# A change to a kernel

A Trainium2 kernel in raw Bass for eight cores. Each change is traced through the code before it is run; then its result is given, and at the end why.

## The inputs

From the reference program:

~~~python
D_MODEL = 1024
BATCH = 32
SEQ = 256
DEPTH = 1
DEC_BATCH = 4
DEC_SEQ = 1024
PAST_LEN = 256
GRID_W = 64
MLA_HEADS = 8
QK_NOPE = 64
QK_ROPE = 32
V_HEAD = 64
Q_LORA = 256
KV_LORA = 128
MLA_WIDTH = MLA_HEADS * V_HEAD
SGU_HEADS = 8
SGU_WIDTH = D_MODEL - MLA_WIDTH
SGU_HEAD_DIM = SGU_WIDTH // SGU_HEADS
CHUNK = 128
D_FF = 4 * D_MODEL
IN_WIDTH = Q_LORA + KV_LORA + QK_ROPE + 2 * SGU_WIDTH
AXIS_PAIRS = QK_ROPE // 4
ROPE_BASE = 10000.0
EPS = 1e-6
Q_BLOCK = 128
N_MOD = 6
ATTN_SCALE = (QK_NOPE + QK_ROPE) ** -0.5
def setup_inputs(seed: int = 0) -> dict:
    key = jax.random.key(seed)
    ks = jax.random.split(key, 24)
    n = lambda k, s, sc: jax.random.normal(k, s, jnp.float32) * sc
    L = DEPTH
    return {
        'x_prompt': n(ks[0], (BATCH, SEQ, D_MODEL), 1.0),
        'x_sample': n(ks[1], (DEC_BATCH, DEC_SEQ, D_MODEL), 1.0),
        'cache_ckv': n(ks[2], (DEC_BATCH, DEPTH, PAST_LEN, KV_LORA), 1.0),
        'cache_krope': n(ks[3], (DEC_BATCH, DEPTH, PAST_LEN, QK_ROPE), 1.0),
        'c': n(ks[4], (DEC_BATCH, D_MODEL), 1.0),
        'c_ctx': n(ks[5], (D_MODEL,), 1.0),
        'w_mod': n(ks[6], (L, D_MODEL, N_MOD * D_MODEL), 0.5 * D_MODEL ** -0.5),
        'b_mod': n(ks[7], (L, N_MOD * D_MODEL), 0.02),
        'g_attn_pre': 1.0 + n(ks[8], (L, D_MODEL), 0.05),
        'g_attn_post': 1.0 + n(ks[9], (L, D_MODEL), 0.05),
        'w_in': n(ks[10], (L, D_MODEL, IN_WIDTH), D_MODEL ** -0.5),
        'g_q': 1.0 + n(ks[11], (L, Q_LORA), 0.05),
        'w_uq': n(ks[12], (L, Q_LORA, MLA_HEADS * (QK_NOPE + QK_ROPE)), Q_LORA ** -0.5),
        'g_kv': 1.0 + n(ks[13], (L, KV_LORA), 0.05),
        'w_ukv': n(ks[14], (L, KV_LORA, MLA_HEADS * (QK_NOPE + V_HEAD)), KV_LORA ** -0.5),
        'w_sgu': n(ks[15], (L, SGU_HEADS, CHUNK, CHUNK), CHUNK ** -0.5),
        'b_sgu': 1.0 + n(ks[16], (L, SGU_HEADS, CHUNK), 0.02),
        'g_sgu': 1.0 + n(ks[17], (L, SGU_WIDTH), 0.05),
        'beta_sgu': n(ks[18], (L, SGU_WIDTH), 0.02),
        'w_o': n(ks[19], (L, D_MODEL, D_MODEL), D_MODEL ** -0.5),
        'g_ffn_pre': 1.0 + n(ks[20], (L, D_MODEL), 0.05),
        'g_ffn_post': 1.0 + n(ks[21], (L, D_MODEL), 0.05),
        'w_ff1': n(ks[22], (L, D_MODEL, D_FF), D_MODEL ** -0.5),
        'w_ff2': n(ks[23], (L, D_FF, D_MODEL), D_FF ** -0.5),
    }
~~~

## The kernel

This version passes the check below. Parts that the changes do not touch are left out, as marked.

~~~python
import contextlib
import itertools
import math
import numpy as np
import concourse.bass as bass
import concourse.mybir as mybir
from concourse.bass_utils import run_bass_kernel_spmd
F32 = mybir.dt.float32
BF16 = mybir.dt.bfloat16
I32 = mybir.dt.int32
AF = mybir.ActivationFunctionType
ALU = mybir.AluOpType
AX = mybir.AxisListType
D = 1024
# ... lines 15 to 21 left out
    def mark(self, key, by=1):
        self.value += by
        self.table[key] = self.value
        return self.sem
    def at(self, key):
        return self.sem, self.table.get(key, 1)
# ... lines 28 to 32 left out
        self.out_dve = out_dve
# ... lines 34 to 43 left out
def build_program(tables):
# ... lines 45 to 50 left out
    def sig(name):
        return Signal(stack.enter_context(nc.semaphore(name)), tables.setdefault(name, {}))
# ... lines 53 to 86 left out
    S = [bank("pair%d" % i, 2 * i, 2) for i in range(2)]
    Q = {i: bank("bank%d" % i, i, 1) for i in range(4, 8)}
    F = [bank("ff%d" % i, i, 1) for i in range(4)]
# ... lines 90 to 104 left out
        at = const_at[0]
# ... lines 106 to 116 left out
    stat = small("stat", [128, 80], F32)
# ... lines 118 to 163 left out
    XF = {g: [put("F" if g == "S" else "J", 4 * t, "xf%s%d" % (g, t), [128, D], F32) for t in range(4)] for g in ("O", "S", "P0", "P1")}
    XNB = {g: put("U" if g == "S" else "K", 0, "xnb" + g, [128, 4, D], BF16) for g in ("O", "S", "P0", "P1")}
# ... lines 166 to 182 left out
    vn = put("R", 4, "vn", [128, 4, 512], BF16)
# ... lines 184 to 188 left out
    otmp = [put("U", 4 * i, "otmp%d" % i, [128, D], F32) for i in range(2)]
# ... lines 190 to 192 left out
    x1 = [put(r, kb, "x1_%d" % i, [128, D], F32) for i, (r, kb) in enumerate(X1_AT)] + XF["P1"]
# ... lines 194 to 217 left out
    w_u_in = sig("w_u_in")
    w_c_in = sig("w_c_in")
    w_sgu_in = sig("w_sgu_in")
    w_o_in = sig("w_o_in")
    ctx_in = sig("ctx_in")
    xf_in = [sig("xf%d_in" % i) for i in range(8)]
    x1_in = [sig("x1_%d_in" % i) for i in range(12)]
    nckv_out = sig("nckv_out")
    nkr_out = sig("nkr_out")
    w1_in = [sig("w1_%d_in" % i) for i in range(8)]
    w2_in = [sig("w2_%d_in" % i) for i in range(8)]
    y_out = sig("y_out")
    silu_act = sig("silu_act")
    rope_act = sig("rope_act")
    stats_act = sig("stats_act")
    inv_dve = sig("inv_dve")
    prep_dve = sig("prep_dve")
    iota_pool = sig("iota_pool")
    rope_dve = sig("rope_dve")
    mod_dve = sig("mod_dve")
    xnb_dve = sig("xnb_dve")
    lat_dve = sig("lat_dve")
    kr_dve = sig("kr_dve")
    qT_dve = sig("qT_dve")
# ... lines 242 to 247 stand in the diff
    tail_act = sig("tail_act")
    tail_dve = sig("tail_dve")
    SRC = {"O": xs[512:1024, :], "S": xs[0:512, :], "P0": xp[0:512, :], "P1": xp[512:1024, :]}
    COND = {"O": 1, "S": 1, "P0": 0, "P1": 0}
    SLOT = {"S": 0, "P0": 4, "P1": 8}
    ROW0 = {"O": None, "S": None, "P0": 0, "P1": 512}
    ORDER = ["S", "O", "P0", "P1"]
    CAT = {"S": 0, "P0": 1, "P1": 0}
    KCOL = {"O": 768, "S": 256, "P0": 0, "P1": 0}
    VTILES = {"S": 10, "P0": 4, "P1": 4}
    q_, V_ = [("q", h) for h in range(8)], [("V", i) for i in range(10)]
    h_ = [("h", kc) for kc in range(8)]
    BESIDE = {"S": [[], [], [("ctx", 0)] + q_[0:2] + V_[0:1], q_[2:4] + V_[1:3], q_[4:6] + [("r", 0)] + V_[3:4], q_[6:8] + V_[4:5] + h_[0:2], [("r", 1)] + h_[2:5] + V_[5:6],
                    h_[5:8] + [("K", (0, 0)), ("K", (0, 512))] + [("lat", t) for t in range(4)]],
              "P0": [[], [], q_[0:2] + [("t", 3), ("K", (0, 0))], q_[2:4] + V_[0:1], q_[4:6] + [("K", (1, 0))], q_[6:8] + V_[1:2], [("K", (2, 0))] + V_[2:3], [("K", (3, 0))] + V_[3:4]]}
    BESIDE["P1"] = BESIDE["P0"]
    LATE_K = [(p, c0) for p in (1, 2, 3) for c0 in (0, 512, 768)]
    OTHER = [V_[6:8], V_[8:10], [("K", (0, 768))]]
    def width(g, c0):
        return 256 if g == "S" and c0 == 512 else 512
    def slots_of(g):
        at, n = {}, 0
        for piece in BESIDE[g]:
            for kind, i in piece:
                at[kind, i] = 4 + n % 4
                n += 2 if kind == "r" else 1
        for k in LATE_K:
            at.setdefault(("K", k), 6)
        if g == "S":
            at.update({V_[6]: 7, V_[7]: 6, V_[8]: 7, V_[9]: 6, ("K", (0, 768)): 7})
        return at
    BANK = {g: slots_of(g) for g in ("S", "P0", "P1")}
    def beside(g, kind, i):
        return Q[BANK[g][kind, i]]
    def second(g, i):
        return Q[4 + (BANK[g]["r", i] - 3) % 4]
    def mod_bank(j):
# ... lines 285 to 290 stand in the diff
    def full_before(g):
        return {"O": None, "S": None, "P0": "S", "P1": "P0"}[g]
    def steps_of(g):
        if g == "S":
            return [(0, 0), (0, 1), (0, 2), (1, 0), (1, 1), (1, 2), (0, 3), (0, 4), (1, 3), (1, 4)] + [(h, i) for h in range(2, 8) for i in range(5)]
        return [(h, 0) for h in range(8)]
    def last_of(g, h):
        return (h, 4) if g == "S" else (h, 0)
    def run(fills):
        for _ in fills:
            pass
    WEAVE = {"S": ["m", "x", "x", "x", "x", "mk", "ky", "ky", "my", "ys", "ms", "y", "tms", "kys", "m", "kf", "mk", "f", "m", "f", "m", "kf",
                   "tm", "kf", "m", "kf", "m", "f", "m", "f", "m", "f", "tm", "f", "m", "f", "f", "f", "", ""],
             "P0": ["oo", "offf", "offf", "tsffs", "sffs", "toff", "oo", "toof"],
             "P1": ["o", "o", "os", "tos", "os", "tops", "opp", "toopp"]}
    def weave(g, n, parts):
        for part in WEAVE[g][n]:
            next(parts[part], None)
    def side_banks():
        at = {}
        o = {g: [[("o", g, t, half)] for t in range(4) for half in range(2)] + [[]] for g in ("S", "P0")}
        contents = {"P0": {"o": o["S"], "f": [[("h", "P1", kc)] for kc in range(8)] + [[("lat", "P1", t)] for t in range(4)] + [[]]},
                    "P1": {"o": o["P0"], "p": [[]] + [[("h2", 0, 2 * i), ("h2", 0, 2 * i + 1)] for i in range(4)]}}
        for g in ("P0", "P1"):
            contents[g]["s"] = [[("sgu", g, k)] for k in range(4)]
# ... lines 316 to 325 left out
    def bank_of(kind, g, *i):
        key = (kind, g) + i
        if key in SIDE:
            return SIDE[key]
        if kind == "o":
            return F[i[1]]
        if kind == "t" and i[0] == 3:
            return F[0] if g == "P1" else beside({"S": "P0", "P0": "P1"}[g], "t", 3)
        if kind == "h2":
            return F[i[0] % 2]
        if g == "O":
            return Q[BANK["S"][kind, i[0]]]
        return Q[7] if g == "P0" or kind in ("sgu", "t") else Q[4 + i[0] % 4]
# ... lines 339 to 346 left out
    def pe_program(pe):
# ... lines 348 to 374 left out
            for kc in range(8):
                mm = pe.matmul(b.ap, sT[:, 2 * kc + c:2 * kc + c + 1].to_broadcast([128, 128]), w[:, kc, :], start=kc == 0, stop=kc == 7)
            mm.then_inc(b.full.mark(("gate", j, c)))
        def mods():
            for j in range(4, 12):
                for i in range(2):
                    if (j // 2) % 3 == 2:
                        mod_gate(j, i)
                    else:
                        mod_columns(j, i)
                    yield
        for j in range(4):
            mod_columns(j, 0)
            mod_columns(j, 1)
        def context():
            b = beside("S", "ctx", 0)
            pe.wait_ge(*ctx_in.at("in"))
            pe.wait_ge(*const.at("ck_zero"))
            claim(b, "ctx")
            for t in range(2):
                pe.transpose(b.ap.bitcast(BF16)[:, t * 128:(t + 1) * 128], cc_ld[:, t, :], ident_bf[:, :])
            for t in range(2):
                mm = pe.transpose(b.ap.bitcast(BF16)[0:96, 512 + t * 128:512 + (t + 1) * 128], ck_ld[:, t, :], ident_bf[:, :])
            mm.then_inc(b.full.mark("ctx"))
# ... lines 399 to 405 stand in the diff
                    mm = pe.transpose(b.ap.bitcast(BF16)[:, t * 128:(t + 1) * 128], XNB[g][:, t, kc * 128:(kc + 1) * 128], ident_bf[:, :])
                mm.then_inc(b.full.mark(("h", g, kc)))
                yield
        def front_lat(g):
            pe.wait_ge(*w_lat_in.at("w"))
            pe.wait_ge(*bank_of("h", g, 6).out_act.at(("h", g, 6)))
            pe.wait_ge(*bank_of("h", g, 7).out_dve.at(("h", g, 7)))
            lo = 256 if g == "O" else 0
            hi = 448 if g in ("O", "S") else 416
            for t in range(4):
                b = bank_of("lat", g, t)
                claim(b, ("lat", g, t))
                for kc in range(8):
                    mm = pe.matmul(b.ap[:, lo:hi], HT[g][:, kc, t * 128:(t + 1) * 128], w_lat_bf[:, kc, lo:hi], start=kc == 0, stop=kc == 7)
                mm.then_inc(b.full.mark(("lat", g, t)))
                yield
        def front(g):
            yield from front_h(g)
            yield from front_lat(g)
            yield
        def latents(g):
            b = latent_bank(g)
            claim(b, ("ckvT", g))
            pe.wait_ge(*lat_dve.at((g, "ckvn")))
# ... lines 430 to 471 left out
        def turn(g, p):
            b = bank_of("t", g, p)
# ... lines 474 to 479 left out
        def projections(g):
            others_h, others_lat = front_h("O"), front_lat("O")
            for n in range(8):
# ... lines 483 to 498 left out
                for kind, k in BESIDE[g][n]:
# ... lines 500 to 528 left out
                    if kind == "t":
                        turn(full_before(g), 3)
# ... lines 531 to 533 left out
        def sgu(g):
            for k in range(4):
                b = bank_of("sgu", g, k)
                claim(b, ("sgu", g, k))
                if k == 0:
                    pe.wait_ge(*w_sgu_in.at("w"))
                    pe.wait_ge(*const.at("selb"))
                    pe.wait_ge(*ln_dve.at((g, 3, "vn")))
                pe.matmul(b.ap.rearrange("p (j n) -> p j n", j=4), selb[:, :], brow[:, k, :].unsqueeze(1).to_broadcast([2, 4, 128]), start=True, stop=True, skip_group_check=True)
                for j in range(4):
                    for i in range(2):
                        mm = pe.matmul(b.ap[i * 64:(i + 1) * 64, j * 128:(j + 1) * 128], vn[:, j, k * 128 + i * 64:k * 128 + (i + 1) * 64], w_sgu_bf[:, 2 * k + i, :],
# ... lines 546 to 548 left out
        def out_proj(g):
            for t in range(4):
                for half in range(2):
                    b = bank_of("o", g, t, half)
                    claim(b, ("o", g, t, half))
                    if t + half == 0:
                        pe.wait_ge(*w_o_in.at("w"))
                        pe.wait_ge(*bank_of("t", g, 3).out_act.at(("t", g, 3)))
                        pe.wait_ge(*bank_of("sgu", g, 3).out_dve.at(("sgu", g, 3)))
# ... lines 558 to 634 left out
        def prep_first():
            for kc in range(8):
                if kc % 2 == 0:
                    yield
                prep_tr(0, kc, bank_of("h2", 0, kc))
# ... lines 640 to 644 left out
        def ff1(sg, fc):
# ... lines 646 to 649 left out
            if fc == 0:
                pe.wait_ge(*bank_of("h2", sg, 6).out_act.at(("h2", sg, 6)))
                pe.wait_ge(*(bank_of("h2", sg, 7).out_act if sg else bank_of("h2", sg, 7).out_dve).at(("h2", sg, 7)))
# ... lines 653 to 685 left out
    def act_program(act):
        def ln_exp(dst, ss, n, key):
            act.activation(out=dst, in_=ss, func=AF.Ln, scale=1.0 / n, bias=eps_col[:, 0:1]).then_inc(stats_act.mark((key, "ln")))
            act.wait_ge(*stats_act.at((key, "ln")))
            act.activation(out=dst, in_=dst, func=AF.Exp, scale=-0.5).then_inc(stats_act.mark((key, "rstd")))
        def square(g, t):
            act.wait_ge(*xin(g, t))
            if t == 0 and before(g):
                act.wait_ge(*stats_act.at((("x", before(g)), "ln")))
                p = {"O": None, "P0": "O", "P1": "P0"}[g]
                if p:
                    act.wait_ge(*bank_of("h", p, 7).full.at(("h", p, 7)))
            act.activation(out=XNB[g][:, t, :], in_=XF[g][t][:, :], func=AF.Square, accum_out=stat[:, t:t + 1]).then_inc(stats_act.mark(("x", g, t)))
        def x_rstd(g):
            act.wait_ge(*stats_act.at(("x", g, 3)))
            if before(g):
                act.wait_ge(*xnb_dve.at((before(g), 3)))
            ln_exp(stat[:, 4:8], stat[:, 0:4], D, ("x", g))
# ... lines 704 to 720 left out
        def front_h(g):
            c = COND[g]
            for kc in range(8):
                if kc % 2 == 0:
                    b = bank_of("h", g, kc)
# ... lines 726 to 731 left out
        def copy_lat(g, tiles):
            for t in tiles:
                b = bank_of("lat", g, t)
# ... lines 735 to 739 left out
        def lat_rstd(g):
            act.wait_ge(*lat_dve.at((g, "ms")))
            if g == "O":
                ln_exp(stat[:, 76:80], stat[:, 72:76], 1.0, ("lat", g))
            else:
                ln_exp(stat[:, 16:24], stat[:, 8:16], 1.0, ("lat", g))
# ... lines 746 to 767 left out
        def turn(g, p):
            b = bank_of("t", g, p)
            act.wait_ge(*b.full.at(("t", g, p)))
            act.activation(out=catT[CAT[g]][:, p, :], in_=b.ap.bitcast(BF16)[:, 0:512], func=AF.Copy).then_inc(b.out_act.mark(("t", g, p)))
        def evac_beside(g, n):
            for kind, k in BESIDE[g][n]:
                b = beside(g, kind, k)
                if kind == "h":
                    next(others_h)
                if kind == "lat":
                    copy_lat("O", [k])
                if kind == "q" and k % 2 == 0:
                    m = 64 if g == "S" else 96
                    act.wait_ge(*b.full.at(("q", g, k)))
                    act.activation(out=qT[0:m, k, :], in_=b.ap[0:m, :], func=AF.Copy).then_inc(b.out_act.mark(("q", g, k)))
                if kind == "V" and (g == "S" or k % 2 == 1):
                    evac_V(g, k)
                if kind == "t":
                    turn(full_before(g), 3)
                if kind == "K":
                    evac_K(g, k)
        def projections(g):
            nxt = {"S": "O", "P0": "P1", "P1": None}[g]
            for n in range(8):
                i, b = n % 4, S[n % 2]
# ... lines 793 to 799 stand in the diff
                    if i == 0 and full_before(g):
                        act.wait_ge(*bank_of("sgu", full_before(g), 3).out_dve.at(("sgu", full_before(g), 3)))
                    act.activation(out=uT[:, i, :], in_=b.ap[:, 0:512], func=AF.Gelu_apprx_tanh).then_inc(b.out_act.mark(("u", g, i)))
                if n == 1:
                    act.wait_ge(*S[1].full.at(("cqnT", g)))
                    act.activation(out=cqnT[:, 1, :], in_=S[1].ap.bitcast(BF16)[:, 1024:1536], func=AF.Copy, scale=cols[:, 33:34]).then_inc(S[1].out_act.mark(("cqnT", g)))
                evac_beside(g, n)
                if n == 7:
                    act.wait_ge(*ln_dve.at((g, 3, "mv")))
                    act.activation(out=stat[:, 24:28], in_=stat[:, 29:36:2], func=AF.Ln, scale=1.0, bias=eps_col[:, 0:1]).then_inc(stats_act.mark(("v", g, "ln")))
                    act.wait_ge(*stats_act.at(("v", g, "ln")))
                    act.activation(out=stat[:, 24:28], in_=stat[:, 24:28], func=AF.Exp, scale=-0.5).then_inc(stats_act.mark(("v", g, "rstd")))
                if nxt == "P1" and n >= 4:
                    square(nxt, i)
                if nxt == "O" and n == 4:
                    for t in range(4):
                        square("O", t)
                    x_rstd("O")
            if nxt == "P1":
                x_rstd(nxt)
            if nxt == "O":
                lat_rstd("O")
        def other():
            yield
            for pieces in OTHER:
# ... lines 825 to 839 left out
                yield
        def ln_exp_o(g, t):
            o = 40 + 4 * (t % 2)
            act.wait_ge(*post_dve.at(("ss", g, t)))
            ln_exp(stat[:, o + 3:o + 4], stat[:, o + 2:o + 3], D, ("o", g, t))
        def out_proj(g):
            for t in range(4):
                o = 40 + 4 * (t % 2)
                for half in range(2):
                    b = bank_of("o", g, t, half)
                    act.wait_ge(*b.full.at(("o", g, t, half)))
                    if half == 0:
                        if t:
                            ln_exp_o(g, t - 1)
                        if t >= 2:
                            act.wait_ge(*post_dve.at(("ss", g, t - 2)))
                    act.activation(out=(junk3 if g == "P1" else junk)[:, half * 512:(half + 1) * 512], in_=b.ap, func=AF.Square, accum_out=stat[:, o + half:o + half + 1]).then_inc(
                        stats_act.mark(("o2", g, t, half)))
                    yield
            ln_exp_o(g, 3)
            yield
        def prep_stats(sg):
            for i in range(2):
                if sg:
                    act.wait_ge(*bank_of("h2", sg - 1, 7).full.at(("h2", sg - 1, 7)))
# ... lines 865 to 871 stand in the diff
                act.wait_ge(*tail_dve.at(("xn2", sg - 1, 1)))
            ln_exp(stat[:, 62:64], stat[:, 60:62], D, ("H", sg))
        def prep_tr(sg, kc, b):
            c = 1 if sg < 2 else 0
            act.wait_ge(*b.full.at(("h2", sg, kc)))
            if kc == 0 and sg >= 2:
                act.wait_ge(*tail_dve.at(("y", sg - 2, 3)))
            if kc == 0 and sg == 0:
                act.wait_ge(*nckv_out.at("P1"))
                act.wait_ge(*nkr_out.at("P1"))
            act.activation(out=h2T[sg % 2][:, kc, :], in_=b.ap.bitcast(BF16)[:, 0:256], func=AF.Identity, scale=modA[:, 1, kc, c:c + 1], bias=modB[:, 1, kc, c:c + 1]).then_inc(
                b.out_act.mark(("h2", sg, kc)))
        def prep_first():
            prep_stats(0)
            for kc in range(8):
                if kc % 2 == 0:
                    yield
                    prep_tr(0, kc, bank_of("h2", 0, kc))
        def turns(g):
            for p in range(3):
                turn(g, p)
                yield
        def attention(g):
            steps = steps_of(g)
            parts = {"S": {"t": turns(g), "m": mods(), "k": late_keys(g), "s": sgu(g), "f": front("P0"), "x": other(), "y": normalised("P0")}, "P0": {"t": turns(g), "o": out_proj("S"), "s": sgu(g), "f": front("P1")},
# ... lines 897 to 914 left out
        def tail_square(sg, b):
# ... lines 916 to 920 left out
            act.activation(out=junk2[:, :], in_=Q[4 + b].ap, func=AF.Square, accum_out=stat[:, 64 + b:65 + b]).then_inc(tail_act.mark((sg, b)))
        def tail_rstd(sg):
# ... lines 923 to 925 left out
            ln_exp(stat[:, 70:72], stat[:, 68:70], D, ("J", sg))
# ... lines 927 to 947 left out
    def dve_program(dve):
# ... lines 949 to 954 left out
        dve.scalar_tensor_tensor(out=cols[:, 50:66], in0=cols[:, 50:66], scalar=1.0, in1=cols[:, 0:16], op0=ALU.add, op1=ALU.mult)
        dve.scalar_tensor_tensor(out=cols[:, 82:98], in0=cols[:, 82:98], scalar=1.0, in1=cols[:, 16:32], op0=ALU.add, op1=ALU.mult).then_inc(prep_dve.mark("gain"))
# ... lines 957 to 974 left out
        def x_norm(g):
            for t in range(4):
                if t == 0:
                    dve.wait_ge(*stats_act.at((("x", g), "rstd")))
                dve.tensor_scalar(out=XNB[g][:, t, :], in0=XF[g][t][:, :], scalar1=stat[:, 4 + t:5 + t], scalar2=None, op0=ALU.mult).then_inc(xnb_dve.mark((g, t)))
        def positions():
            dve.wait_ge(*mt_in.at("m"))
            step(dve.tensor_scalar(out=tpos[:, 0:512], in0=tpos[:, 0:512], scalar1=mt[:, 0:1], scalar2=None, op0=ALU.add), "q_row")
            step(dve.tensor_tensor(out=tmpa[:, 0:512], in0=cpos[:, 0:512], in1=tpos[:, 0:512], op=ALU.subtract), "q_diff")
            step(dve.scalar_tensor_tensor(out=ang[:, 0:512], in0=tmpa[:, 0:512], scalar=pcol[:, 2:3], in1=tpos[:, 0:512], op0=ALU.mult, op1=ALU.add), "q_pos")
            dve.wait_ge(*rope_act.at("freq"))
            step(dve.tensor_scalar(out=ang[:, 0:512], in0=ang[:, 0:512], scalar1=pcol[:, 1:2], scalar2=None, op0=ALU.mult), "q_ang")
            step(dve.tensor_scalar(out=tpos[:, 512:640], in0=cpos[:, 512:640], scalar1=pcol[:, 4:5], scalar2=mt[:, 0:1], op0=ALU.add, op1=ALU.add), "k_row0")
            step(dve.tensor_scalar(out=tpos[:, 640:768], in0=cpos[:, 640:768], scalar1=pcol[:, 4:5], scalar2=mt[:, 1:2], op0=ALU.add, op1=ALU.add), "k_row1")
            step(dve.tensor_scalar(out=tmpa[:, 512:768], in0=tpos[:, 512:768], scalar1=-1.0, scalar2=pcol[:, 5:6], op0=ALU.mult, op1=ALU.add), "k_diff")
            step(dve.tensor_tensor(out=tmpa[:, 512:768], in0=tmpa[:, 512:768], in1=fax[:, :], op=ALU.mult), "k_axis")
            step(dve.tensor_tensor(out=tmpa[:, 512:768], in0=tmpa[:, 512:768], in1=tpos[:, 512:768], op=ALU.add), "k_pos")
            step(dve.tensor_tensor(out=ang[:, 512:768], in0=tmpa[:, 512:768], in1=ffr[:, :], op=ALU.mult), "k_ang")
        def angle(name, shift):
            step(dve.tensor_scalar(out=tmpa[:], in0=ang[:], scalar1=shift, scalar2=None, op0=ALU.add), (name, "shift"))
# ... lines 995 to 997 left out
            step(dve.scalar_tensor_tensor(out=tmpa[:], in0=m_[:], scalar=-2 * math.pi, in1=tmpa[:], op0=ALU.mult, op1=ALU.add), (name, "rest"))
            step(dve.tensor_scalar(out=m_[:], in0=tmpa[:], scalar1=math.pi, scalar2=-2 * math.pi, op0=ALU.is_gt, op1=ALU.mult), (name, "over"))
            step(dve.tensor_tensor(out=tmpa[:], in0=tmpa[:], in1=m_[:], op=ALU.add), (name, "down"))
            step(dve.tensor_scalar(out=m_[:], in0=tmpa[:], scalar1=-math.pi, scalar2=2 * math.pi, op0=ALU.is_lt, op1=ALU.mult), (name, "under"))
            step(dve.tensor_tensor(out=tmpa[:], in0=tmpa[:], in1=m_[:], op=ALU.add), (name, "wrap"))
        def mod_columns(j, i):
# ... lines 1004 to 1008 left out
            if vec == 0:
                dve.tensor_tensor(out=to, in0=b.ap[:, 4 * i:4 * i + 4], in1=bias, op=ALU.add).then_inc(b.out_dve.mark(("mod", j, i)))
            else:
# ... lines 1012 to 1015 left out
                dve.tensor_tensor(out=to, in0=to, in1=bias, op=ALU.add).then_inc(mod_dve.mark((j, i)))
        def mod_gate(j, c):
# ... lines 1018 to 1023 left out
            dve.tensor_tensor(out=G, in0=b.ap, in1=bm[half][:, :], op=ALU.add).then_inc(b.out_dve.mark(("gate", j, c)))
# ... lines 1025 to 1038 left out
        x_norm("S")
        dve.wait_ge(*rope_act.at("ST"))
        step(dve.tensor_scalar(out=pcol[:, 6:7], in0=pcol[:, 3:4], scalar1=2.0, scalar2=-1.0, op0=ALU.mult, op1=ALU.add), "p_sign")
# ... lines 1042 to 1052 left out
        def front_h(g):
            c = COND[g]
            for kc in range(8):
                if kc % 2 == 1:
                    b = bank_of("h", g, kc)
# ... lines 1058 to 1060 left out
                    dve.tensor_scalar(out=HT[g][:, kc, :], in0=b.ap.bitcast(BF16)[:, 0:512], scalar1=modA[:, 0, kc, c:c + 1], scalar2=modB[:, 0, kc, c:c + 1],
                                      op0=ALU.mult, op1=ALU.add).then_inc(b.out_dve.mark(("h", g, kc)))
                yield
        def front_lat(g):
# ... lines 1065 to 1068 left out
            for t in range(4):
                b = bank_of("lat", g, t)
                if t == 0 and g != "S":
                    dve.wait_ge(*lat_dve.at((full_before(g), "ms")))
                if g == "S":
                    dve.wait_ge(*b.out_act.at(("lat", g, t)))
                else:
                    dve.wait_ge(*b.full.at(("lat", g, t)))
                    if t == 0:
                        dve.wait_ge(*lat_dve.at((full_before(g), "cqn")))
# ... lines 1079 to 1088 left out
                if t == 3:
                    aggregate(3)
                    ms = stat[:, 8:16].rearrange("p (t k) -> p t k", k=2)
# ... lines 1092 to 1094 left out
                    dve.tensor_tensor(out=ms, in0=ms, in1=agg[:, :, :, 1], op=ALU.add).then_inc(lat_dve.mark((g, "ms")))
                yield
        def lat_stats_O():
            for t in range(4):
                dve.wait_ge(*bank_of("lat", "O", t).out_act.at(("lat", "O", t)))
# ... lines 1100 to 1105 left out
            dve.tensor_tensor(out=stat[:, 72:76], in0=agg_o[:, :, 0], in1=agg_o[:, :, 0], op=ALU.mult).then_inc(lat_dve.mark(("O", "m2")))
            dve.wait_ge(*lat_dve.at(("O", "m2")))
            dve.tensor_tensor(out=stat[:, 72:76], in0=stat[:, 72:76], in1=agg_o[:, :, 1], op=ALU.add).then_inc(lat_dve.mark(("O", "ms")))
        def lat_norm(g):
            dve.wait_ge(*stats_act.at((("lat", g), "rstd")))
            rstd = stat[:, 16:24].rearrange("p (t k) -> p t k", k=2)
            lt, lo = (lat_o, 0) if g == "O" else (lat, 256)
            rk = stat[:, 76:80].unsqueeze(2) if g == "O" else rstd[:, :, 1:2]
# ... lines 1114 to 1123 left out
            if ROW0[g] is None:
# ... lines 1125 to 1131 left out
                if g != "O":
                    dve.tensor_tensor(out=cqn[:, :, :], in0=lat[:, :, 0:256], in1=rstd[:, :, 0:1].to_broadcast([128, 4, 256]), op=ALU.mult).then_inc(lat_dve.mark((g, "cqn")))
                dve.wait_ge(*lat_dve.at((g, "turned")))
                dve.tensor_tensor(out=krb[:, :, 64:96], in0=kr, in1=ks, op=ALU.add).then_inc(lat_dve.mark((g, "krb")))
            else:
                dve.tensor_tensor(out=ckvn_f[:, :, :], in0=ckvn_f[:, :, :], in1=gk, op=ALU.mult).then_inc(lat_dve.mark((g, "ckvn_f")))
                dve.tensor_tensor(out=cqn[:, :, :], in0=lat[:, :, 0:256], in1=rstd[:, :, 0:1].to_broadcast([128, 4, 256]), op=ALU.mult).then_inc(lat_dve.mark((g, "cqn")))
# ... lines 1139 to 1164 left out
        def rope_half(g, i):
# ... lines 1166 to 1176 left out
            dve.tensor_tensor(out=rq[:, :], in0=qr0[:, :], in1=qr1[:, :], op=ALU.add).then_inc(qT_dve.mark(("sum", i)))
# ... lines 1178 to 1201 left out
        def value_stats(g, i):
# ... lines 1203 to 1205 left out
            dve.bn_stats(out=bnv[:, i, :], in_=gv[:, i, :]).then_inc(ln_dve.mark((g, i, "bn")))
            dve.wait_ge(*ln_dve.at((g, i, "bn")))
            dve.bn_aggr(out=stat[:, 28 + 2 * i:30 + 2 * i], in_=bnv[:, i, :]).then_inc(ln_dve.mark((g, i, "mv")))
            dve.wait_ge(*ln_dve.at((g, i, "mv")))
            dve.scalar_tensor_tensor(out=gv[:, i, :], in0=gv[:, i, :], scalar=stat[:, 28 + 2 * i:29 + 2 * i], in1=gsgu_bc[:, :], op0=ALU.subtract, op1=ALU.mult).then_inc(
                ln_dve.mark((g, i, "gain")))
        def projections(g):
            evac_latents(g)
            dve.wait_ge(*S[1].full.at(("cqnT", g)))
            dve.tensor_scalar(out=cqnT[:, 0, :], in0=S[1].ap.bitcast(BF16)[:, 0:512], scalar1=cols[:, 32:33], scalar2=None, op0=ALU.mult).then_inc(S[1].out_dve.mark(("cqnT", g)))
            for n in range(2, 8):
                evac_beside(g, n)
                if n == 2:
                    dve.wait_ge(*S[0].out_dve.at(("ckvT", g)))
                    if g == "S":
                        dve.wait_ge(*beside("S", "ctx", 0).out_dve.at("ctx"))
                        for i in range(1, 4):
                            cp = dve.tensor_copy(KTs[i][64:96, 0:768], KTs[0][64:96, 0:768])
                    else:
                        cp = dve.tensor_copy(KTp[64:96, :, :], krTp[64:96, :].unsqueeze(1).to_broadcast([32, 8, 512]))
                    cp.then_inc(kr_dve.mark((g, "all")))
                if 2 <= n < 6:
                    value_stats(g, n - 2)
                if g == "S" and n == 4:
                    x_norm("O")
            if g == "S":
                lat_stats_O()
                lat_norm("O")
            dve.wait_ge(*stats_act.at(("v", g, "rstd")))
# ... lines 1235 to 1242 stand in the diff
            for i in range(1, 4):
                cp = dve.tensor_copy(KTs[i][64:96, 768:1280], KTs[0][64:96, 768:1280])
            cp.then_inc(kr_dve.mark(("O", "all")))
            yield
            for pieces in OTHER:
                for kind, k in pieces:
                    if kind == "K":
                        evac_K("S", k)
                yield
        def normalised(g):
            for t in range(5):
                yield
            x_norm(g)
            yield
        def sgu(g):
            for k in range(4):
                b = bank_of("sgu", g, k)
                dve.wait_ge(*b.full.at(("sgu", g, k)))
                dve.wait_ge(*S[k % 2].out_act.at(("u", g, k)))
                dve.tensor_tensor(out=catT[CAT[g]][:, 4 + k, :], in0=b.ap, in1=uT[:, k, :], op=ALU.mult).then_inc(b.out_dve.mark(("sgu", g, k)))
                yield
        def out_proj(g):
            c = COND[g]
# ... lines 1266 to 1272 stand in the diff
            for t in range(4):
                o = 40 + 4 * (t % 2)
                for half in range(2):
# ... lines 1276 to 1294 stand in the diff
            for i in range(2):
                dve.tensor_scalar(out=xn2[:, i, :], in0=x1[2 * sg + i][:, :], scalar1=stat[:, 62 + i:63 + i], scalar2=None, op0=ALU.mult).then_inc(tail_dve.mark(("xn2", sg, i)))
        def prep_first():
            prep_stats(0)
            for kc in range(8):
                if kc % 2 == 0:
                    yield
                else:
                    b = bank_of("h2", 0, kc)
                    dve.wait_ge(*b.full.at(("h2", 0, kc)))
                    if kc == 1:
                        dve.wait_ge(*nckv_out.at("P1"))
                        dve.wait_ge(*nkr_out.at("P1"))
                    dve.tensor_scalar(out=h2T[0][:, kc, :], in0=b.ap.bitcast(BF16)[:, 0:256], scalar1=modA[:, 1, kc, 1:2], scalar2=modB[:, 1, kc, 1:2],
                                      op0=ALU.mult, op1=ALU.add).then_inc(b.out_dve.mark(("h2", 0, kc)))
        def turns(g):
            for p in range(3):
                yield
        def attention(g):
            steps = steps_of(g)
            parts = {"S": {"t": turns(g), "m": mods(), "k": late_keys(g), "s": sgu(g), "f": front("P0"), "x": other(), "y": normalised("P0")}, "P0": {"t": turns(g), "o": out_proj("S"), "s": sgu(g), "f": front("P1")},
                     "P1": {"t": turns(g), "o": out_proj("P0"), "s": sgu(g), "p": prep_first()}}[g]
            def normalise(h):
                b = acc_bank(g, h)
                sums = b.ap[:, 0:264].rearrange("p (t d) -> p t d", d=66)
# ... lines 1320 to 1355 left out
        def tail_sum(sg):
            dve.tensor_reduce(out=stat[:, 68:70], in_=stat[:, 64:68].rearrange("p (i h) -> p i h", h=2), axis=AX.X, op=ALU.add).then_inc(tail_dve.mark(("ss", sg)))
        def tail_add(sg, b):
            i = b // 2
            if b == 0:
                dve.wait_ge(*stats_act.at((("J", sg), "rstd")))
            dve.wait_ge(*Q[4 + b].out_dve.at(("f2", sg)))
            dve.scalar_tensor_tensor(out=x1[2 * sg + i][:, half(b)], in0=tail_tmp(sg, b), scalar=stat[:, 70 + i:71 + i], in1=x1[2 * sg + i][:, half(b)], op0=ALU.mult, op1=ALU.add).then_inc(
# ... lines 1364 to 1369 left out
                        tail_gate(sg - 1, b)
                    if fc == 2:
                        tail_sum(sg - 1)
                ff1(sg, fc)
                if sg == 0 and 2 <= fc < 11:
                    next(last)
                if sg and fc in (4, 5):
                    tail_add(sg - 1, 2 * (fc - 4))
                    tail_add(sg - 1, 2 * (fc - 4) + 1)
                if sg + 1 < 6 and fc == 10:
                    prep_stats(sg + 1)
        for b in range(4):
            tail_gate(5, b)
        tail_sum(5)
        for b in range(4):
            tail_add(5, b)
    def pool_program(pool):
        def mod_dma(j):
            w, s = wm(j)
            pool.dma_start(out=w[:], in_=w_mod[j]).then_inc(s.mark(j, 16), 16)
        def x_dma(g):
            for t in range(4):
                pool.dma_start(out=XF[g][t][:, :], in_=SRC[g][t * 128:(t + 1) * 128, :]).then_inc(xf_in[t + (4 if g == "S" else 0)].mark(g, 16), 16)
        def residual_dma(g, tiles):
# ... lines 1394 to 1399 stand in the diff
            pool.affine_select(out=t, in_=t, compare_op=ALU.not_equal, fill=1.0, base=0, pattern=pattern, channel_multiplier=1).then_inc(const.mark(key))
        x_dma("S")
        mod_dma(0)
        eye(ident_f[:, :], "ident_f", [[-1, 128]])
        eye(ident_bf[:, :], "ident_bf", [[-1, 128]])
        pool.memset(eps_col[:], EPS).then_inc(const.mark("eps"))
        pool.iota(pidx[:], pattern=[[0, 1]], base=0, channel_multiplier=1)
        pool.iota(fidx[:], pattern=[[0, 8], [1, 32]], base=0, channel_multiplier=0)
        pool.iota(tpos[:, 0:512], pattern=[[1, 8], [0, 64]], base=0, channel_multiplier=0, allow_small_or_imprecise_dtypes=True)
        pool.iota(cpos[:, 0:512], pattern=[[0, 8], [1, 64]], base=0, channel_multiplier=0, allow_small_or_imprecise_dtypes=True)
        pool.iota(cpos[:, 512:768], pattern=[[0, 2], [2, 4], [0, 32]], base=0, channel_multiplier=0, allow_small_or_imprecise_dtypes=True).then_inc(iota_pool.mark("all"))
        mod_dma(1)
        mod_dma(2)
        mod_dma(3)
        pool.dma_start(out=w_lat_bf[:], in_=w_lat).then_inc(w_lat_in.mark("w", 16), 16)
        eye(selb[:, :].rearrange("p (a b) -> p a b", a=2), "selb", [[-1, 2], [0, 64]])
        pool.memset(krb[:, :, 0:64], 0.0).then_inc(const.mark("krb"))
        pool.memset(ck_ld[:, :, 0:64], 0.0).then_inc(const.mark("ck_zero"))
        pool.dma_start(out=cc_ld[:], in_=cckv.rearrange("(t p) d -> p t d", p=128)).then_inc(ctx_in.mark("ckv", 16), 16)
        pool.dma_start(out=ck_ld[:, :, 64:96], in_=ckr.rearrange("(t p) d -> p t d", p=128)).then_inc(ctx_in.mark("in", 16), 16)
        pool.dma_start(out=w_v_bf[:], in_=w_v).then_inc(w_v_in.mark("w", 16), 16)
        pool.dma_start(out=w_uq_bf[:], in_=w_uq).then_inc(w_c_in.mark(0, 16), 16)
        pool.dma_start(out=w_uqs_bf[:], in_=w_uqs).then_inc(w_c_in.mark(3, 16), 16)
        pool.dma_start(out=w_uk_bf[:], in_=w_uk).then_inc(w_c_in.mark(2, 16), 16)
        pool.dma_start(out=w_uvl_bf[:], in_=w_uvl).then_inc(w_c_in.mark(4, 16), 16)
        pool.wait_ge(*rope_dve.at(("C", "wrap")))
        pool.dma_start(out=w_uqr_bf[:], in_=w_uqr).then_inc(w_c_in.mark("w", 16), 16)
        x_dma("O")
        pool.dma_start(out=w_u_bf[:], in_=w_u).then_inc(w_u_in.mark("w", 16), 16)
        pool.dma_start(out=w_sgu_bf[:], in_=w_sgu).then_inc(w_sgu_in.mark(0, 16), 16)
        pool.dma_start(out=brow[:], in_=b_sgu).then_inc(w_sgu_in.mark("w", 16), 16)
        pool.wait_ge(*mod_bank(3).full.at(("mod", 3, 1)))
        pool.memset(Vt[:, :, :, 64:66], 1.0).then_inc(ones_pool.mark("ones"))
        pool.wait_ge(*xnb_dve.at(("S", 3)))
        for j in range(4, 12):
            if j >= 6:
                pool.wait_ge(*mod_bank(j - 2).full.at(("gate", j - 2, 1) if (j - 2) // 2 % 3 == 2 else ("mod", j - 2, 1)))
            mod_dma(j)
            if j == 5:
                pool.wait_ge(*xnb_dve.at(("O", 3)))
                x_dma("P0")
        pool.wait_ge(*xnb_dve.at(("P0", 3)))
        x_dma("P1")
        pool.wait_ge(*Q[6].full.at(("gate", 11, 1)))
        pool.dma_start(out=w_o_bf[:], in_=w_o).then_inc(w_o_in.mark("w", 16), 16)
        pool.wait_ge(*Q[5].full.at(("acc", "S", 7)))
        pool.wait_ge(*mod_dve.at((11, 1)))
        residual_dma("S", range(4))
        def w1_dma(i):
# ... lines 1449 to 1459 stand in the diff
        residual_dma("P0", range(2, 4))
        w1_dma(1)
        pool.wait_ge(*beside("P1", "K", (3, 0)).full.at(("K", "P1", 3, 0)))
        pool.wait_ge(*beside("P1", "V", 3).full.at(("V", "P1", 3)))
# ... lines 1464 to 1474 stand in the diff
        w1_dma(4)
        w2_dma(4)
        w1_dma(5)
        pool.wait_ge(*bank_of("o", "P1", 3, 1).out_dve.at(("o", "P1", 3, 1)))
        w2_dma(5)
        w1_dma(6)
        w2_dma(6)
        w1_dma(7)
        pool.wait_ge(*x1_dve.at(("P1", 3)))
        w2_dma(7)
    def sp_program(sp):
        def gate_rows_dma(j):
            sp.dma_start(out=bm[j % 2][:], in_=b_mod[j].partition_broadcast(128)).then_inc(bm_in[j % 2].mark(j, 16), 16)
            sp.dma_start(out=gp[j % 2][:], in_=g_post[j // 6, j % 2].partition_broadcast(128)).then_inc(gp_in[j % 2].mark(j, 16), 16)
        def latents_out(g):
            r = slice(ROW0[g], ROW0[g] + 512)
            sp.wait_ge(*lat_dve.at((g, "ckvn_f")))
            sp.dma_start(out=nckv[r, :].rearrange("(t p) d -> p t d", p=128), in_=ckvn_f[:, :, :]).then_inc(nckv_out.mark(g, 16), 16)
            sp.dma_start(out=nkr[r, :].rearrange("(t p) d -> p t d", p=128), in_=lat[:, :, 384:416]).then_inc(nkr_out.mark(g, 16), 16)
        sp.dma_start(out=rows_s[0:16, :], in_=cond).then_inc(cond_in.mark("c", 16), 16)
        sp.dma_start(out=rows[0:98, :], in_=grow).then_inc(rows_in.mark("g", 16), 16)
        sp.dma_start(out=mt[:], in_=meta.partition_broadcast(128)).then_inc(mt_in.mark("m", 16), 16)
        sp.dma_start(out=gkv_bc[:], in_=g_kv.partition_broadcast(128)).then_inc(kv_in.mark("all", 16), 16)
        sp.wait_ge(*mod_bank(3).full.at(("mod", 3, 1)))
# ... lines 1499 to 1508 left out
        for sg in range(6):
            for i in range(2):
# ... lines 1511 to 1513 left out
                sp.dma_start(out=dst, in_=x1[s][:, :]).then_inc(y_out.mark(s, 16), 16)
# ... lines 1515 to 1594 left out
~~~

## The check

Each version is built for the chip and then run in the instruction-level simulator with its race detector on. The run must end, and the outputs must be finite and agree with the reference within bounds. A version can fail by a data race, a semaphore race, a deadlock, NaN or inf, wrong values, a read of memory that it has not written, or a refusal by the build. The simulator fills memory that was never written with NaN and refuses most reads of bytes that still belong to an earlier tile.

## Change 1, to the kernel above

~~~diff
--- before.py
+++ after.py
@@ -242,6 +242,8 @@
     ln_dve = sig("ln_dve")
     post_dve = sig("post_dve")
     x1_dve = sig("x1_dve")
+    x1_pool = sig("x1_pool")
+    xnb_pool = sig("xnb_pool")
     ones_pool = sig("ones_pool")
     prep_act = sig("prep_act")
     hid_dve = sig("hid_dve")
@@ -285,6 +287,10 @@
         return Q[4 + j] if j < 4 else Q[6]
     def xin(g, t):
         return xf_in[t + (4 if g == "S" else 0)].at(g)
+    def x1_done(g, t):
+        return (x1_dve if g == "P1" else x1_pool).at((g, t))
+    def xnb_done(g, t):
+        return (xnb_pool if g == "P1" else xnb_dve).at((g, t))
     def before(g):
         i = ORDER.index(g)
         return ORDER[i - 1] if i else None
@@ -399,7 +405,7 @@
         def front_h(g):
             for kc in range(8):
                 if kc == 0:
-                    pe.wait_ge(*xnb_dve.at((g, 3)))
+                    pe.wait_ge(*xnb_done(g, 3))
                 b = bank_of("h", g, kc)
                 claim(b, ("h", g, kc))
                 for t in range(4):
@@ -793,7 +799,7 @@
                 if n < 4:
                     act.wait_ge(*b.full.at(("v", g, i)))
                     if i == 0 and full_before(g):
-                        act.wait_ge(*x1_dve.at((full_before(full_before(g)), 3)) if full_before(full_before(g)) else ln_dve.at((full_before(g), 3, "vn")))
+                        act.wait_ge(*x1_done(full_before(full_before(g)), 3) if full_before(full_before(g)) else ln_dve.at((full_before(g), 3, "vn")))
                     act.activation(out=gv[:, i, :], in_=b.ap[:, 0:512], func=AF.Gelu_apprx_tanh).then_inc(b.out_act.mark(("v", g, i)))
                 else:
                     act.wait_ge(*b.full.at(("u", g, i)))
@@ -865,7 +871,7 @@
                     if sg >= 2:
                         act.wait_ge(*tail_dve.at(("y", sg - 2, 3)))
                 else:
-                    act.wait_ge(*x1_dve.at(("S", i)))
+                    act.wait_ge(*x1_done("S", i))
                 act.activation(out=xn2[:, i, :], in_=x1[2 * sg + i][:, :], func=AF.Square, accum_out=stat[:, 60 + i:61 + i]).then_inc(prep_act.mark(("ss", sg, i)))
             act.wait_ge(*prep_act.at(("ss", sg, 1)))
             if sg:
@@ -1235,8 +1241,6 @@
             for t in range(4):
                 dve.wait_ge(*ln_dve.at((g, t, "gain")))
                 dve.scalar_tensor_tensor(out=vn[:, t, :], in0=gv[:, t, :], scalar=stat[:, 24 + t:25 + t], in1=beta_bc[:, :], op0=ALU.mult, op1=ALU.add).then_inc(ln_dve.mark((g, t, "vn")))
-            if g == "P0":
-                x_norm("P1")
         def other():
             evac_latents("O")
             dve.wait_ge(*latent_bank("O").out_dve.at(("ckvT", "O")))
@@ -1266,7 +1270,7 @@
             def finish(t):
                 s = SLOT[g] + t
                 dve.wait_ge(*stats_act.at((("o", g, t), "rstd")))
-                dve.wait_ge(*(xin("P1", t) if g == "P1" else x1_in[s].at("x")))
+                dve.wait_ge(*xin("P1", t))
                 o = 40 + 4 * (t % 2)
                 dve.wait_ge(*bank_of("o", g, t, 1).out_dve.at(("o", g, t, 1)))
                 dve.scalar_tensor_tensor(out=x1[s][:, :], in0=otmp[t % 2][:, :], scalar=stat[:, o + 3:o + 4], in1=x1[s][:, :], op0=ALU.mult, op1=ALU.add).then_inc(x1_dve.mark((g, t)))
@@ -1276,19 +1280,20 @@
                     b = bank_of("o", g, t, half)
                     dve.wait_ge(*stats_act.at(("o2", g, t, half)))
                     if half == 0 and t >= 2:
-                        dve.wait_ge(*x1_dve.at((g, t - 2)))
+                        dve.wait_ge(*x1_done(g, t - 2))
                     if t + half == 0:
                         dve.wait_ge(*ln_dve.at(("P0" if g == "S" else "P1", 3, "vn")))
                         if g != "S":
-                            dve.wait_ge(*x1_dve.at(({"P0": "S", "P1": "P0"}[g], 3)))
+                            dve.wait_ge(*x1_done({"P0": "S", "P1": "P0"}[g], 3))
                     dve.tensor_tensor(out=otmp[t % 2][:, half * 512:(half + 1) * 512], in0=b.ap, in1=G_a[:, c, half * 512:(half + 1) * 512], op=ALU.mult).then_inc(
                         b.out_dve.mark(("o", g, t, half)))
-                    if half == 0 and t:
+                    if half == 0 and t and g == "P1":
                         finish(t - 1)
                     if half == 1:
                         dve.tensor_tensor(out=stat[:, o + 2:o + 3], in0=stat[:, o:o + 1], in1=stat[:, o + 1:o + 2], op=ALU.add).then_inc(post_dve.mark(("ss", g, t)))
                     yield
-            finish(3)
+            if g == "P1":
+                finish(3)
             yield
         def prep_stats(sg):
             dve.wait_ge(*stats_act.at((("H", sg), "rstd")))
@@ -1394,6 +1399,19 @@
             for t in tiles:
                 s = SLOT[g] + t
                 pool.dma_start(out=x1[s][:, :], in_=SRC[g][t * 128:(t + 1) * 128, :]).then_inc(x1_in[s].mark("x", 16), 16)
+        def x_norm(g):
+            for t in range(4):
+                if t == 0:
+                    pool.wait_ge(*stats_act.at((("x", g), "rstd")))
+                pool.tensor_scalar(out=XNB[g][:, t, :], in0=XF[g][t][:, :], scalar1=stat[:, 4 + t:5 + t], scalar2=None, op0=ALU.mult).then_inc(xnb_pool.mark((g, t)))
+        def finish(g, t):
+            s = SLOT[g] + t
+            o = 40 + 4 * (t % 2)
+            pool.wait_ge(*bank_of("o", g, t, 1).out_dve.at(("o", g, t, 1)))
+            pool.wait_ge(*bank_of("o", g, t, 0).out_dve.at(("o", g, t, 0)))
+            pool.wait_ge(*stats_act.at((("o", g, t), "rstd")))
+            pool.wait_ge(*x1_in[s].at("x"))
+            pool.scalar_tensor_tensor(out=x1[s][:, :], in0=otmp[t % 2][:, :], scalar=stat[:, o + 3:o + 4], in1=x1[s][:, :], op0=ALU.mult, op1=ALU.add).then_inc(x1_pool.mark((g, t)))
         def eye(t, key, pattern):
             pool.memset(t, 0.0).then_inc(const.mark((key, "zero")))
             pool.wait_ge(*const.at((key, "zero")))
@@ -1449,11 +1467,16 @@
             pool.dma_start(out=w1[i][:], in_=w_ff1[i]).then_inc(w1_in[i].mark("w", 16), 16)
         def w2_dma(i):
             pool.dma_start(out=w2[i][:], in_=w_ff2[i]).then_inc(w2_in[i].mark("w", 16), 16)
+        x_norm("P1")
+        finish("S", 0)
+        finish("S", 1)
         pool.wait_ge(*bank_of("h", "P1", 7).full.at(("h", "P1", 7)))
         w1_dma(0)
+        finish("S", 2)
         pool.wait_ge(*bank_of("lat", "P1", 3).full.at(("lat", "P1", 3)))
         pool.wait_ge(*bank_of("sgu", "P0", 3).full.at(("sgu", "P0", 3)))
         w2_dma(0)
+        finish("S", 3)
         pool.wait_ge(*S[1].full.at(("v", "P1", 3)))
         residual_dma("P0", range(2))
         pool.wait_ge(*S[1].full.at(("u", "P1", 3)))
@@ -1464,11 +1487,15 @@
         pool.wait_ge(*kr_dve.at(("P1", "all")))
         pool.wait_ge(*ln_dve.at(("P1", 3, "vn")))
         w2_dma(1)
+        finish("P0", 0)
+        finish("P0", 1)
         pool.wait_ge(*bank_of("sgu", "P1", 3).out_dve.at(("sgu", "P1", 3)))
         w1_dma(2)
         w2_dma(2)
+        finish("P0", 2)
         pool.wait_ge(*bank_of("o", "P0", 3, 1).full.at(("o", "P0", 3, 1)))
         w1_dma(3)
+        finish("P0", 3)
         pool.wait_ge(*acc_bank("P1", 7).out_dve.at(("acc", "P1", 7)))
         w2_dma(3)
         pool.wait_ge(*bank_of("t", "P1", 3).full.at(("t", "P1", 3)))
~~~

### Trace

1. Hunks, in order.
 - New semaphores `x1_pool`, `xnb_pool`.
 - Helpers `x1_done` and `xnb_done`: P1's x1 stays on `x1_dve`, S and P0 go to `x1_pool`; P1's xnb goes to `xnb_pool`.
 - PE `front_h`: waits through `xnb_done(g, 3)`.
 - ACT `projections` (before writing `gv`) and `prep_stats(0)`: wait through `x1_done`.
 - DVE `projections`: loses `x_norm("P1")`.
 - DVE `out_proj`: `finish` only for P1; waits for `otmp` reuse through `x1_done`.
 - Pool: new `x_norm` (reads XF[P1], stat 4:8; writes XNB[P1]) and `finish` (reads `otmp`, stat `o+3`; updates x1[0..7] in place).
 - Pool calls: x_norm(P1) and finish(S,0..3), finish(P0,0..3) placed among the weight DMAs.

2. Are the new Pool operands legal? `XNB`, `XF`, `otmp`, `x1` and `stat` come from `put` or `small` and are SBUF buffers; none is a bank's `.ap`. The Trainium skill's PSUM page bars GpSimd from PSUM, and neither instruction touches it. `otmp` is an SBUF copy of the gated bank, already made by DVE. Scalars are [128,1] F32. The Trainium skill does not say whether GpSimd has `scalar_tensor_tensor`; a small build risk stays. The two-input form has no PSUM or alignment problem.

3. Does x_norm(P1) on Pool read finished data? Pool waits for `(("x","P1"),"rstd")`. ACT's chain before it: square(P1,0..3) waits `xin`, then Ln and Exp. So the XF loads, the junk writes of Square into XNB[P1], and stat 4:8 are all behind the wait. Square(P1,0) waits `bank_of("h","P0",7).full`, so PE has finished reading P0's XNB in the same place in K. Stat 4:8 has no later writer printed, since P1 is last in ORDER.

4. Who reads XNB[P1]? PE `front_h("P1")` waits `xnb_pool` >= 4, four increments by one engine in a row, so all four tiles are complete. For S, O and P0 it still uses `xnb_dve`, whose marks remain. `x_rstd(P1)` waits `before("P1")` = P0, on `xnb_dve`, still produced. w1_dma(0) is behind `h(P1,7).full`, after PE's reads. DVE finish(P1) overwrites XF[P1] = x1[8..11] much later, past the P1 front and projections, which need xnb_pool 4. Closed.

5. Does finish(g,t) see both halves of `otmp` and the right rstd? It waits out_dve for halves 1 and 0, the rstd, and `x1_in[s]`. Order between consecutive DVE writes is not assumed; each half has its own wait. `residual_dma("S")` stands before finish(S,0); P0 rows 0-1 and 2-3 are both issued before finish(P0,0). Each x1 slot has one DMA with its own semaphore, and 16 means landed.

6. Is `otmp` overwritten while Pool still reads it? Two buffers. t=2 half 0: DVE waits x1_pool(g,0), value 1 for S, 5 for P0. t=3 half 0 waits (g,1), 2 or 6. Half 1 follows on the same engine behind that wait. P0 t=0 waits x1_done("S",3) = 4, covering buffers 0 and 1. P1 t=0 waits x1_done("P0",3) = 8; within P1, x1_dve counts 1 to 4. ACT's `gv` write for P1 waits x1_done("S",3) also, as full_before(full_before("P1")) is S; for P0 the inner result is None and the ln_dve branch applies.

7. Is stat `o+3` overwritten? Columns 43 and 47 alternate. ACT's next write of column 43 after t=0 is ln_exp_o(g,2), which waits post_dve("ss",g,2). DVE issues that add after half 0 of t=2, behind x1_done(g,0). For the next group, ln_exp_o(P0,0) waits ss(P0,0), which is behind x1_done("S",3), so finish(S,2) is done too; P1 likewise is behind (P0,3). The accumulator columns `o`, `o+1` are not read by Pool. Closed.

8. Could Pool, in order, block against DVE or ACT? First attention(P0). The `o` calls by weave: n0 two, n1 one, n2 one, n5 one, n6 two, n7 two: nine, against 8+1 yields. Half steps: t0 at n0, t1 at n1 and n2, t2h0 at n5, t2h1 and t3h0 at n6, t3h1 and the end at n7. ACT gives rstd(S,0) at t1h0 (n1), rstd(S,1) at t2h0 (n5), rstd(S,2) at t3h0, rstd(S,3) at the end. DVE at t2h0 needs finish(S,0), which Pool runs after x_norm(P1), itself dependent on ACT's projections(P0). ACT at t2h0 gets bank (S,2,0) from PE and ss(S,1) from DVE's t1h1; neither needs finish(S,1).
 `f` calls: 3+3+2+2+2+1 = 13, equal to 8+4+1. h(P1,7) falls at n3 and lat(P1,3) by n5, with no wait on Pool beyond x_norm(P1). So Pool sits in finish(S,1) until n5, then its h wait is already met; w1_dma(0) is merely late. finish(S,2) needs n6, the lat and sgu(P0,3) waits are met, and finish(S,3) needs the end of n7.

9. ACT projections(P1) then waits finish(S,3). Is a Pool wait before it satisfied only by P1's projections? No: `S[1].full.at(("v","P1",3))` comes after finish(S,3). Closed.

10. Attention(P1): `o` at n0, n1, n2, n3, n4, n5, n6 and twice at n7. Before finish(P0,0), the printed Pool waits (K, V, kr and vn of P1) all belong to projections; a few waits between are outside the printed diff context only where unchanged DMAs stand. rstd(P0,0) comes at t1h0 (n2), rstd(P0,1) at t2h0 (n4). DVE t2h0 at n4 needs finish(P0,0), met; t3h0 at n6 needs finish(P0,1), which stands before the wait for sgu(P1,3).out_dve (s at n2 to n5). finish(P0,2) needs t3h0 at n6. The wait `o(P0,3,1).full` is n7 on PE, with its bank not dependent on finish(P0,3). finish(P0,3) gets the last rstd at n7, and only later out_proj(P1) on DVE waits it. `acc(P1,7)` stands behind. No cycle.

11. Do later x1 readers see Pool's writes? ACT prep_stats(0) waits (S,0) and (S,1) by x1_done; DVE's xn2 follows its rstd. prep_stats(1) on ACT: ACT already waited (S,3) in projections(P1); DVE waited it at P0 t=0. For sg 2 and 3, DVE waited (P0,3) at the start of out_proj(P1) (fc 2 of sg 0), before xn2(1) at fc 10; ACT's wait on h2(1,7).full descends from that xn2 through PE. Tail writes and y come later still. `x1_dve.at(("P1",3))` on Pool still has its mark. A missed key would become a wait for 1 through `get(key, 1)`; none is printed, and the left-out stretches cannot be judged.

12. Semaphores: each new one has a single incrementing engine, monotone values, and no clear. The delayed weight DMAs feed feed-forward work only, so no earlier instruction waits on them.

13. Weighing: no fault found. The riskiest new access is Pool's read of `otmp` against DVE's rewrite, closed by `dve.wait_ge(*x1_done(g, t - 2))` and the (S,3)/(P0,3) wait for the next group. The remaining risks are builder support for the GpSimd form and an unseen stale key. Forecast: passes.

Verdict before the run: it passes the check (chance of passing: 86 in 100).

### Result

The version was refused by the build.

~~~text
ValueError: I-8055: Engine Pool is invalid for TensorScalarPtr instruction. Must be DVE. A scalar_tensor_tensor runs only on the Vector engine (DVE), and the compiler refuses the program. Use nc.vector.scalar_tensor_tensor
  line 1556, in _get_program: build_program(tables)
  line 1548, in build_program: pool_program(nc.gpsimd)
  line 1471, in pool_program: finish("S", 0)
  line 1414, in finish: pool.scalar_tensor_tensor(out=x1[s][:, :], in0=otmp[t % 2][:, :], scalar=stat[:, o + 3:o + 4], in1=x1[s][:, :], op0=ALU.mult, op1=ALU.add).then_inc(x1_pool.mark((g, t)))
~~~

## Trying a fix

Step 2 left open whether Pool has the form; the message settles it. `pool.scalar_tensor_tensor` in the new `finish`, line 1414, becomes a TensorScalarPtr instruction that only DVE accepts. The build stops at the first call, `finish("S", 0)` on line 1471, so all eight calls have the same fault. `x_norm("P1")` stands just before that call and its `pool.tensor_scalar` got through, so the scaling form is accepted at that stage. The repair has to compute `otmp * rstd + x1` on Pool: a `tensor_scalar` multiply in place in `otmp`, then a `tensor_tensor` add into `x1`, with a semaphore wait between them. Only the add may carry the mark `(g, t)`, since DVE and ACT take that mark as leave to rewrite `otmp` or read `x1`. Returning `finish` to DVE would undo the move.

~~~diff
--- before.py
+++ after.py
@@ -1412,5 +1412,7 @@
             pool.wait_ge(*stats_act.at((("o", g, t), "rstd")))
             pool.wait_ge(*x1_in[s].at("x"))
-            pool.scalar_tensor_tensor(out=x1[s][:, :], in0=otmp[t % 2][:, :], scalar=stat[:, o + 3:o + 4], in1=x1[s][:, :], op0=ALU.mult, op1=ALU.add).then_inc(x1_pool.mark((g, t)))
+            pool.tensor_scalar(out=otmp[t % 2][:, :], in0=otmp[t % 2][:, :], scalar1=stat[:, o + 3:o + 4], scalar2=None, op0=ALU.mult).then_inc(x1_pool.mark(("scaled", g, t)))
+            pool.wait_ge(*x1_pool.at(("scaled", g, t)))
+            pool.tensor_tensor(out=x1[s][:, :], in0=otmp[t % 2][:, :], in1=x1[s][:, :], op=ALU.add).then_inc(x1_pool.mark((g, t)))
         def eye(t, key, pattern):
             pool.memset(t, 0.0).then_inc(const.mark((key, "zero")))
~~~

Both forms should be accepted on Pool. `x1_pool` now gains two per tile, so S ends at 8 and P0 at 16, and every printed reader takes its count through `at`. The in-place write follows both `out_dve` waits, and rewriting `otmp` waits for the add, so neither races. No space is added. What remains is a later refusal, or an ordering in a left-out line that the early stop hid; passing is likely. Chance of passing: 84 in 100.

The patched version passed the check.

The run confirms that the split form builds and passes the check; the patched version was not run on a chip. The patch cures the fault and keeps all eight `finish` calls on Pool. It gives up the fused instruction: each tile takes two Pool instructions with a wait between them, and `otmp` is rewritten in place. No other printed Pool line uses the fused form, so nothing else needs mending.

## Why change 1 failed

Which operations an engine accepts is a rule of the build, apart from where the operands lie: the refusal states that the fused scalar-and-tensor form belongs to the Vector engine. Before the change these lines met that rule because `finish` stood in `dve_program` and called `dve.scalar_tensor_tensor`. The change moved the work to another queue and kept its form.

On a chip. The build refuses this version, so no program exists and nothing reaches a chip.

The trace in hindsight. Step 2 reached the right line and let it go. It checked that the operands lay in SBUF and then wrote "a small build risk stays". The legality of the operation on that engine was left open, yet step 13 opened with "no fault found".

The printed code gave a warning: every other printed `scalar_tensor_tensor` is on `dve`, and no printed Pool line used it before the change. The GPSIMD page of the Trainium skill measures a `tensor_tensor` add on that engine, which offered a plain form for half of the work. None of this proves the refusal, but it called for a larger share of doubt than 14 in 100.

Recounted, the weave calls of steps 8 and 10 hold: nine `o` calls in each group and thirteen `f` calls in P0. The patched version keeps those placements and the waits around them, and its pass bears out the absence of a deadlock there.

To carry over. When a change moves an instruction from the Vector engine to Pool, check that the operation itself exists on Pool, separately from its operands and memory. A fused `scalar_tensor_tensor` is DVE only by this message, while the `tensor_scalar` and `tensor_tensor` of the patched version were accepted on Pool.
